# Moving the first token block's output-gate projection into the attention head loop, with the PSUM banks of the score and merge stages and the order of the layer-norm sums rearranged around it

A Trainium2 kernel in raw Bass, reviewed for correctness before it was run.

## The reference

~~~python
import jax, jax.numpy as jnp
from jax import lax
import numpy as np
D_MODEL = 2048
BATCH = 1
SEQ = 512
DEPTH = 1
GLA_HEADS = 4
GLA_KEY_WIDTH = D_MODEL // 2
GLA_VAL_WIDTH = D_MODEL
GLA_DK = GLA_KEY_WIDTH // GLA_HEADS
GLA_DV = GLA_VAL_WIDTH // GLA_HEADS
GLA_GATE_RANK = 16
GLA_GATE_NORMALIZER = 16.0
GLA_CHUNK = 64
CONV_CHANNELS = D_MODEL
CONV_KERNEL = 31
PEER_HEADS = 8
PEER_N_KEYS = 128
PEER_N_EXPERTS = PEER_N_KEYS * PEER_N_KEYS
PEER_DKEY = 256
PEER_HALF = PEER_DKEY // 2
PEER_TOPK = 16
PEER_TOKEN_BLOCK = 128
EPS = 1e-6
IN_SIZES = (GLA_KEY_WIDTH, GLA_KEY_WIDTH, GLA_VAL_WIDTH, GLA_VAL_WIDTH,
            GLA_GATE_RANK, GLA_GATE_RANK, 2 * CONV_CHANNELS, D_MODEL, D_MODEL)
IN_WIDTH = 2 * GLA_KEY_WIDTH + 2 * GLA_VAL_WIDTH + 2 * GLA_GATE_RANK + 2 * CONV_CHANNELS + 2 * D_MODEL
kernel_name = "hybrid_gla_conformer_peer_encoder"
def _rmsnorm(x, g):
    xf = x.astype(jnp.float32)
    y = xf * lax.rsqrt(jnp.mean(xf * xf, axis=-1, keepdims=True) + EPS)
    return (y * g.astype(jnp.float32)).astype(x.dtype)
def _layernorm(x, g, b):
    xf = x.astype(jnp.float32)
    mu = jnp.mean(xf, axis=-1, keepdims=True)
    xc = xf - mu
    y = xc * lax.rsqrt(jnp.mean(xc * xc, axis=-1, keepdims=True) + EPS)
    return (y * g.astype(jnp.float32) + b.astype(jnp.float32)).astype(x.dtype)
def _to_heads(t, n_heads):
    B, S, W = t.shape
    return t.reshape(B, S, n_heads, W // n_heads).transpose(0, 2, 1, 3)
def _gla_scan(q, k, v, log_a, strict):
    B, H, S, dk = q.shape
    dv = v.shape[-1]
    nc = S // GLA_CHUNK
    def chunks(t):
        return jnp.moveaxis(t.reshape(B, H, nc, GLA_CHUNK, t.shape[-1]), 2, 0)
    mask = jnp.tril(jnp.ones((GLA_CHUNK, GLA_CHUNK), bool), -1 if strict else 0)[:, :, None]
    def step(state, inp):
        qc, kc, vc, gc = inp
        b = jnp.cumsum(gc.astype(jnp.float32), axis=2)
        inter = jnp.einsum('bhid,bhde->bhie', qc * jnp.exp(b), state)
        diff = b[:, :, :, None, :] - b[:, :, None, :, :]
        decay = jnp.where(mask, jnp.exp(jnp.where(mask, diff, 0.0)), 0.0)
        scores = jnp.einsum('bhid,bhjd,bhijd->bhij', qc, kc, decay)
        intra = jnp.einsum('bhij,bhje->bhie', scores, vc)
        b_last = b[:, :, -1:, :]
        new_state = (jnp.exp(b_last[:, :, 0, :])[..., None] * state
                     + jnp.einsum('bhjd,bhje->bhde', kc * jnp.exp(b_last - b), vc))
        return new_state, inter + intra
    state0 = jnp.zeros((B, H, dk, dv), jnp.float32)
    _, o = lax.scan(step, state0, (chunks(q), chunks(k), chunks(v), chunks(log_a)))
    return jnp.moveaxis(o, 0, 2).reshape(B, H, S, dv)
def _peer(h, w_q, keys, u_tab, v_tab):
    T, D = h.shape
    def block(hb):
        tb = hb.shape[0]
        q = (hb @ w_q).reshape(tb, PEER_HEADS, 2, PEER_HALF)
        s = jnp.einsum('thcd,hcnd->thcn', q, keys).astype(jnp.float32)
        s_top, i_top = lax.top_k(s, PEER_TOPK)
        cand_s = s_top[:, :, 0, :, None] + s_top[:, :, 1, None, :]
        cand_i = i_top[:, :, 0, :, None] * PEER_N_KEYS + i_top[:, :, 1, None, :]
        cand_s = cand_s.reshape(tb, PEER_HEADS, PEER_TOPK * PEER_TOPK)
        cand_i = cand_i.reshape(tb, PEER_HEADS, PEER_TOPK * PEER_TOPK)
        best_s, best_pos = lax.top_k(cand_s, PEER_TOPK)
        idx = jnp.take_along_axis(cand_i, best_pos, axis=-1)
        gate = jax.nn.softmax(best_s, axis=-1)
        u = jnp.take(u_tab, idx, axis=0)
        act = jax.nn.gelu(jnp.einsum('thkd,td->thk', u, hb).astype(jnp.float32), approximate=False)
        w = (gate * act).astype(hb.dtype)
        return jnp.einsum('thk,thkd->td', w, jnp.take(v_tab, idx, axis=0))
    out = lax.map(block, h.reshape(T // PEER_TOKEN_BLOCK, PEER_TOKEN_BLOCK, D))
    return out.reshape(T, D)
def setup_inputs(seed: int = 0) -> dict:
    key = jax.random.key(seed)
    ks = jax.random.split(key, 24)
    L, D = DEPTH, D_MODEL
    def nrm(k, shape, scale):
        return jax.random.normal(k, shape, jnp.float32) * scale
    return {
        "x": nrm(ks[0], (BATCH, SEQ, D), 1.0),
        "norm1_g": 1.0 + nrm(ks[1], (L, D), 0.02),
        "w_in": nrm(ks[2], (L, D, IN_WIDTH), D ** -0.5),
        "gla_gk_fwd_w": nrm(ks[3], (L, GLA_GATE_RANK, GLA_KEY_WIDTH), GLA_GATE_RANK ** -0.5),
        "gla_gk_fwd_b": nrm(ks[4], (L, GLA_KEY_WIDTH), 0.1),
        "gla_gk_bwd_w": nrm(ks[5], (L, GLA_GATE_RANK, GLA_KEY_WIDTH), GLA_GATE_RANK ** -0.5),
        "gla_gk_bwd_b": nrm(ks[6], (L, GLA_KEY_WIDTH), 0.1),
        "gla_onorm_g": 1.0 + nrm(ks[7], (L, GLA_HEADS, GLA_DV), 0.02),
        "gla_w_o": nrm(ks[8], (L, GLA_VAL_WIDTH, D), GLA_VAL_WIDTH ** -0.5),
        "conv_w": nrm(ks[9], (L, CONV_KERNEL, CONV_CHANNELS), CONV_KERNEL ** -0.5),
        "conv_b": nrm(ks[10], (L, CONV_CHANNELS), 0.01),
        "conv_ln_g": 1.0 + nrm(ks[11], (L, CONV_CHANNELS), 0.02),
        "conv_ln_b": nrm(ks[12], (L, CONV_CHANNELS), 0.01),
        "conv_w_pw2": nrm(ks[13], (L, CONV_CHANNELS, D), CONV_CHANNELS ** -0.5),
        "w_out": nrm(ks[14], (L, D, D), D ** -0.5),
        "norm2_g": 1.0 + nrm(ks[15], (L, D), 0.02),
        "peer_w_q": nrm(ks[16], (L, D, PEER_HEADS * PEER_DKEY), D ** -0.5),
        "peer_keys": nrm(ks[17], (L, PEER_HEADS, 2, PEER_N_KEYS, PEER_HALF), PEER_HALF ** -0.5),
        "peer_u": nrm(ks[18], (L, PEER_N_EXPERTS, D), D ** -0.5),
        "peer_v": nrm(ks[19], (L, PEER_N_EXPERTS, D), PEER_HEADS ** -0.5),
        "final_norm_g": 1.0 + nrm(ks[20], (D,), 0.02),
    }
def reference(x, norm1_g, w_in, gla_gk_fwd_w, gla_gk_fwd_b, gla_gk_bwd_w, gla_gk_bwd_b,
              gla_onorm_g, gla_w_o, conv_w, conv_b, conv_ln_g, conv_ln_b, conv_w_pw2, w_out,
              norm2_g, peer_w_q, peer_keys, peer_u, peer_v, final_norm_g):
    B, S, D = x.shape
    offsets = np.cumsum(IN_SIZES)[:-1].tolist()
    for l in range(DEPTH):
        h = _rmsnorm(x, norm1_g[l])
        proj = h @ w_in[l]
        q, k, v, og, gkf, gkb, glu, ga, gb = jnp.split(proj, offsets, axis=-1)
        qh = _to_heads(q, GLA_HEADS) * (GLA_DK ** -0.5)
        kh = _to_heads(k, GLA_HEADS)
        vh = _to_heads(v, GLA_HEADS)
        log_af = jax.nn.log_sigmoid((gkf @ gla_gk_fwd_w[l] + gla_gk_fwd_b[l]).astype(jnp.float32)) / GLA_GATE_NORMALIZER
        log_ab = jax.nn.log_sigmoid((gkb @ gla_gk_bwd_w[l] + gla_gk_bwd_b[l]).astype(jnp.float32)) / GLA_GATE_NORMALIZER
        o_f = _gla_scan(qh, kh, vh, _to_heads(log_af, GLA_HEADS), False)
        flip = lambda t: jnp.flip(t, axis=2)
        o_b = flip(_gla_scan(flip(qh), flip(kh), flip(vh), flip(_to_heads(log_ab, GLA_HEADS)), True))
        o = (o_f + o_b).transpose(0, 2, 1, 3)
        o = _rmsnorm(o, gla_onorm_g[l])
        o = (o * jax.nn.silu(og.reshape(B, S, GLA_HEADS, GLA_DV))).reshape(B, S, GLA_VAL_WIDTH).astype(x.dtype)
        y_a = o @ gla_w_o[l]
        a_in, a_gate = jnp.split(glu, 2, axis=-1)
        u = a_in * jax.nn.sigmoid(a_gate)
        u = lax.conv_general_dilated(u, conv_w[l][:, None, :], window_strides=(1,),
                                     padding=[(CONV_KERNEL // 2, CONV_KERNEL // 2)],
                                     dimension_numbers=('NWC', 'WIO', 'NWC'),
                                     feature_group_count=CONV_CHANNELS) + conv_b[l]
        u = jax.nn.silu(_layernorm(u, conv_ln_g[l], conv_ln_b[l]))
        y_b = u @ conv_w_pw2[l]
        merged = jax.nn.sigmoid(ga) * y_a + jax.nn.sigmoid(gb) * y_b
        x = x + merged @ w_out[l]
        h2 = _rmsnorm(x, norm2_g[l]).reshape(B * S, D)
        x = x + _peer(h2, peer_w_q[l], peer_keys[l], peer_u[l], peer_v[l]).reshape(B, S, D)
    return _rmsnorm(x, final_norm_g)
_drawn_inputs = setup_inputs
def setup_inputs(seed=0):
    import zlib
    import numpy as np
    out = dict(_drawn_inputs(seed))
    spreads = {}
    factors = {'gla_gk_fwd_b': 3.084,
     'gla_gk_bwd_b': 3.06,
     'gla_onorm_g': 46.358,
     'conv_b': 4.042,
     'conv_ln_g': 40.974,
     'conv_ln_b': 80.518,
     'final_norm_g': 23.715,
     'norm2_g': 15.858}
    for name, (base, spread) in spreads.items():
        noise = np.random.default_rng([zlib.crc32(name.encode()), seed]).standard_normal(out[name].shape)
        drawn = base * np.exp(spread * noise) if base else spread * noise
        out[name] = __import__('jax').numpy.asarray(drawn.astype(out[name].dtype))
    for name, factor in factors.items():
        out[name] = (out[name] * factor).astype(out[name].dtype)
    return out
~~~

## The kernel before

This version passed the check below.

Parts that the change does not touch are left out, as marked.

~~~python
import concourse.bass as bass
from concourse import mybir
from contextlib import ExitStack
import numpy as np
P = 128
F32 = mybir.dt.float32
U32 = mybir.dt.uint32
I32 = mybir.dt.int32
ALU = mybir.AluOpType
ACT = mybir.ActivationFunctionType
AX = mybir.AxisListType
D = 2048
T = 512
KT = D // P
NB = T // P
HEADS = 4
DK = 256
DV = 512
MT = DK // P
RANK = 16
TAPS = 31
PAD = TAPS // 2
EPS = 1e-6
PH = 8
NK = 128
TOP = 16
REF = P // 2
CLAMP = 16.0 * 80.0
LOW = -3.0e38
WQ, WK, WOG, WGLU, WGATE, WGA, WGB = 0, 8, 16, 32, 48, 64, 80
OV, OOG, OGK = 2048, 4096, 6144
R_N1, R_CB, R_LG, R_LB, R_CW = 0, 1, 2, 3, 4
R_GK = R_CW + TAPS
R_N2 = R_GK + 1
ROWS = R_N2 + 1
# ... lines 36 to 38 left out
GL = P + PAD
KEEP = P - PAD
TN = T1 - PAD
TILE = 2048
RING = 4
QUART = KT // 4
HEAD_TILES = 8
SB_GLU0 = HEADS * HEAD_TILES
SB_OG0 = SB_GLU0 + 32
SB_MA0 = SB_OG0 + 16
SB_MB0 = SB_MA0 + 32
SB_OUT0 = SB_MB0 + 32
SB_WQ0 = SB_OUT0 + 16
SB_GLU1 = SB_WQ0 + 2 * PH
SB_OG1 = SB_GLU1 + 4
SB_MA1 = SB_OG1 + 32
# ... lines 55 to 63 left out
UNITS = NB * PH
SIDE = 3 * PH
STEPS = 2 * PH * TOP
SLOTS = 4
TURN_AT = (4, 14, 25, 36, 46, 55, 64, 73, 81)
OG_AT = (4, 7)
IT_AT = (2, 5)
X1_AT = 80
GB_AT = 79
XC_AT, SQUARE_AT = 84, 85
RSTD_AT, ROOT_AT, RECIP_AT = 89, 89, 90
SCALE1_AT, SILU1_AT = 91, 91
PW_AT = 95
# ... lines 77 to 80 left out
FIND_AT = 5
EARLY = {0: 3, 1: 4, 2: 5, 3: 6}
BEHIND_HEAD = {1: 2, 2: 4, 3: 5}
# ... lines 84 to 88 left out
SUMS_FROM = P + 106
COPY_AT = 11
CLOSE_AT, LAST_CLOSE_AT = 0, 1
PARTS_AT = (1, 2, 4, 5, 7, 8, 9, 10)
EXP_AT = 11
GATE_OUT_AT = 12
SCORES_AT = 13
SUMS_AT, ROOTS_AT, SCALE_AT = 9, 12, 14
QUERY_FROM, QUERY_STEP = 4, 4
# ... lines 98 to 111 left out
    def step(self, ins):
        self.mark(ins)
        self.wait()
def hold(eng, sem, value, passed):
    eng.wait_ge(sem, value)
    eng.sem_inc(passed, 1)
def hybrid_block(nc, x, x_t, col_rows, w_in, w_v, w_ga, w_gb, w_gk, gk_f_w, gk_b_w, onorm_g, w_o, w_oq, w_pw2, w_pwq, w_out, norm2_g, w_q,
                 keys, uv_tab, final_g, out):
    def piece(w, at):
        return w[bass.ds(at, 1)].rearrange("a p f -> p (a f)")
    ctx = ExitStack()
    with ctx:
        def sb(name, shape, dt=F32):
            return ctx.enter_context(nc.sbuf_tensor(name, shape, dt))
        def sem(name):
            return ctx.enter_context(nc.semaphore(name))
# ... lines 128 to 139 left out
        YB = KT * T
        YB = KT * T
        RU, MG = YB, YB + 2 * SLOTS * D
        SG = MG + 4096
# ... lines 144 to 162 left out
        o_ = [0]
        def take(*shape):
            n = 1
            for d in shape:
# ... lines 167 to 177 left out
        t_abs = take(T)
        t_l = take(T)
        t_b = take(T)
        t_d = take(T)
        t_e = take(T)
        on = take(2, DV)
        dec = take(4, 4)
        dif = take(4)
        later = take(P)
        reset = take(T)
        gbc_o = take(D)
        gkw = take(DK)
        glow = take(T)
# ... lines 191 to 250 left out
        REST = PH - 1
# ... lines 252 to 274 left out
        HAD = 16 * STEPS // SLOTS
# ... lines 276 to 287 left out
        ps = [ctx.enter_context(nc.psum_tensor(f"bank{n}", [P, 512], F32)) for n in range(8)]
# ... lines 289 to 333 left out
        for name in ("glu0", "m0", "glu1", "ma1", "mb1", "m2"):
            pair[name] = dict(gate=sem(name + "_gate"), sig=sem(name + "_sig"), val=sem(name + "_val"),
                              use=sem(name + "_use"))
        cv0_done = sem("cv0_done")
        cv1_done = sem("cv1_done")
        tap1 = sem("tap1")
        og0 = dict(mm=sem("og0_mm"), sig=sem("og0_sig"), used=sem("og0_used"))
        og1 = dict(mm=sem("og1_mm"), sig=sem("og1_sig"), used=sem("og1_used"))
        ln0, ln1 = ({what: sem(f"ln{n}_{what}")
                     for what in ("sum", "xc", "sq", "ms", "root", "scaled", "act")}
                    for n in range(2))
        ln0["added"] = sem("ln0_added")
        ln1["sq_used"] = sem("ln1_sq_used")
# ... lines 347 to 396 left out
        def w_tile(n):
            return view(wring, (n % RING) * TILE, KT, P)
        def w_quart(n):
            return view(wring, (n % RING) * TILE, QUART, 512)
        def reached(m, first, count):
            at = m * NB * NB + first
            return reach[:, at:at + (count - 1) * (NB + 1) + 1:NB + 1, :]
        def reach_flat(m, first, count):
            at = m * NB * NB + first
            return reach[:, at:at + count, :].rearrange("p b t -> p (b t)")
        def o_bank(c):
            return ps[(4, 5, 0, 1)[c]]
        @block.sync
        def _(sp):
            sp.dma_start(cols[:], col_rows).then_inc(cols_in, 16)
            sp.dma_start(wgk, w_gk).then_inc(wgk_in, 16)
            for c in range(4):
                sp.dma_start(hT[:, 4 * c:4 * c + 4, :], x_t[:, 4 * c:4 * c + 4, :]).then_inc(x_in[c], 16)
            def load(n, i, per, src):
                hold(sp, w_used, i * per + (n + 1), sp_passed)
                sp.dma_start(slot_all(n), src).then_inc(w_in_slot[n % RING], 16)
            def loads(n, i, per, w, at, count):
                for m in range(count):
                    load(n + m, i, per, piece(w, at + m))
            with sp.Fori(0, HEADS) as h:
                loads(0, h, HEAD_TILES, w_in, h * 2 + WQ, 2)
                loads(2, h, HEAD_TILES, w_in, h * 2 + WK, 2)
                loads(4, h, HEAD_TILES, w_v, h * 4, 4)
            def pair_loads(first, w_gate, o_gate, w_val, o_val):
                with sp.Fori(0, KT // 2) as i:
                    loads(first, i, 4, w_gate, i * 2 + o_gate, 2)
                    loads(first + 2, i, 4, w_val, i * 2 + o_val, 2)
            def row_loads(first, w, o):
                with sp.Fori(0, KT // 4) as i:
                    loads(first, i, 4, w, i * 4 + o, 4)
            pair_loads(SB_GLU0, w_in, WGATE, w_in, WGLU)
            row_loads(SB_OG0, w_in, WOG)
            def group_loads(first, w_gate, w_val):
                with sp.Fori(0, KT // 4) as i:
                    loads(first, i, 8, w_gate, i * 4, 4)
                    loads(first + 4, i, 8, w_val, i * 4, 4)
            group_loads(SB_MA0, w_ga, w_oq)
            group_loads(SB_MB0, w_gb, w_pwq)
# ... lines 440 to 467 left out
            for half in range(2):
                part = slice(half * (D // 2), (half + 1) * (D // 2))
                sp.wait_ge(fin_y, NB + 1 + 2 * half)
                sp.dma_start(out_d[NB - 1][:, part], y_last[:, part]).then_inc(out_done, 16)
            sp.wait_ge(out_done, 16 * (NB + 1))
        @block.gpsimd
        def _(pool):
            G = nc.gpsimd
            G.memset(ident[:], 0.0).then_inc(const_step, 1)
            pool.wait_ge(const_step, 1)
            G.affine_select(out=ident[:], in_=ident[:], compare_op=ALU.not_equal, fill=1.0, base=0,
                            pattern=[[-1, P]], channel_multiplier=1).then_inc(consts, 1)
            G.memset(ones_d, 1.0 / D).then_inc(consts, 1)
            G.memset(later, 1.0).then_inc(const_step, 1)
            pool.wait_ge(const_step, 2)
            G.affine_select(out=later, in_=later, compare_op=ALU.is_ge, fill=0.0, base=-1,
# ... lines 484 to 486 left out
            G.memset(reset.rearrange("p (c t) -> p c t", t=P)[:, :, 0:1], 0.0).then_inc(consts, 1)
            G.iota(iota_i, pattern=[[1, TOP]], base=0, channel_multiplier=0).then_inc(const_step, 1)
            pool.wait_ge(const_step, 4)
            G.tensor_copy(iota16[:], iota_i).then_inc(consts, 1)
# ... lines 491 to 514 left out
        def _(act):
            A = nc.scalar.activation
            for c in range(4):
                act.wait_ge(x_in[c], 16)
                A(sq_x[:, 4 * c:4 * c + 2, :], hT[:, 4 * c:4 * c + 2, :], ACT.Square).then_inc(n1_sq, 1)
            act.wait_ge(n1_ms, 1)
            A(rstd_x, rstd_x, ACT.Sqrt).then_inc(n1_root, 1)
            act.dma_start(gbc_o, onorm_g.rearrange("a h e -> a (h e)").broadcast_to([P, D])).then_inc(gbc_in, 16)
            with act.Fori(0, HEADS) as h:
                act.dma_start(gkw[0:RANK, :], gk_f_w[0][:, bass.ds(h * DK, DK)]).then_inc(gkw_in, 16)
                act.dma_start(gkw[32:32 + RANK, :], gk_b_w[0][:, bass.ds(h * DK, DK)]).then_inc(gkw_in, 16)
                for n in range(4):
                    act.wait_ge(q_mm, h * 4 + (n + 1))
                    dst = qT[:, n, :] if n < 2 else kT[:, n - 2, :]
                    A(dst, ps[n][:], ACT.Copy, scale=DK ** -0.5 if n < 2 else 1.0).then_inc(q_ev, 1)
                for u in range(4):
                    fwd = u < 2
# ... lines 532 to 538 left out
                    act.wait_ge(z_dif, h * 4 + (u + 1))
                    A(t_e, t_d, ACT.Exp, scale=1.0 / 16 if fwd else -1.0 / 16).then_inc(z_dec, 1)
                    A(dec[:, u, 0:3], dif[:, 0:3], ACT.Exp, scale=1.0 / 16).then_inc(z_dec, 1)
                    act.wait_ge(z_dec, h * 12 + (3 * u + 2))
                    A(t_d, t_d, ACT.Exp, scale=-1.0 / 16 if fwd else 1.0 / 16).then_inc(z_dec, 1)
                    act.wait_ge(z_qk, h * 4 + (u + 1))
                for b in range(NB):
                    act.wait_ge(v_mm, h * 4 + (b + 1))
                    A(v_tok[:, b, :], ps[b][:], ACT.Copy).then_inc(v_ev, 1)
                for j in range(NB):
                    act.wait_ge(sc_mm, h * 4 + (j + 1))
                    A(pair_w[:, j, :], ps[4 + j][:], ACT.Copy).then_inc(sc_ev, 1)
                def ot_out(c):
                    act.wait_ge(ot_tr, h * 4 + (c + 1))
                    A(oT[:, bass.ds(h * 4, 4), c * P:c * P + P],
                      ps[6 + c % 2][:].rearrange("p (m t) -> p m t", t=P), ACT.Copy).then_inc(ot_ev, 1)
                for c in range(NB):
                    act.wait_ge(o_mm, h * 4 + (c + 1))
                    if c:
                        act.wait_ge(o_sum, h * 4 + c)
                    A(t_abs, o_bank(c)[:], ACT.Square, accum_out=small[:, 16 + c:17 + c]).then_inc(o_sum, 1)
                    act.wait_ge(o_ms, h * 4 + (c + 1))
                    A(small[:, 24 + c:25 + c], small[:, 20 + c:21 + c], ACT.Sqrt).then_inc(o_root, 1)
                    if c:
                        ot_out(c - 1)
                ot_out(NB - 1)
            def two(bank, w):
                return ps[bank][:, 0:2 * w].rearrange("p (m t) -> p m t", t=w)
            def gates0(name, dst, w, base=0):
                p = pair[name]
                with act.Fori(0, KT // 4) as i:
                    for m in range(2):
                        act.wait_ge(p["gate"], i * 2 + (base + m + 1))
                        act.wait_ge(p["use"], i * 2 + (base + m + 1))
                        A(dst[:, m], two(4 + 2 * m, w), ACT.Sigmoid).then_inc(p["sig"], 1)
            gates0("glu0", sig0, GL)
            act.dma_start(gbc2, norm2_g.broadcast_to([P, D])).then_inc(gbc_in, 16)
            act.dma_start(keysT, keys.rearrange("p (h n) -> p h n", n=NK)).then_inc(keys_in, 16)
            def og0_silu(n):
                act.wait_ge(og0["mm"], n + 1)
                A(ps[n][:, 0:2 * P], ps[n][:, 0:2 * P], ACT.Silu).then_inc(og0["sig"], 1)
            def group_gate0(n):
                p = pair["m0"]
                act.wait_ge(p["gate"], n + 1)
                act.wait_ge(p["use"], n + 1)
                A(sigm0[:, n % 2, :], ps[4 + 2 * (n % 2)][:], ACT.Sigmoid).then_inc(p["sig"], 1)
            for n in range(8):
                og0_silu(n)
            for g in range(4):
                act.wait_ge(ln0["xc"], g + 1)
                A(sq0[:, 4 * g:4 * g + 4, :], cv[:, 4 * g:4 * g + 4, 0:P], ACT.Square).then_inc(ln0["sq"], 1)
            group_gate0(0)
            act.wait_ge(ln0["ms"], 1)
            A(root0, rstd0, ACT.Sqrt).then_inc(ln0["root"], 1)
            def ln_out(ln, t, lo, hi):
                A(cv[:, t, lo:hi], cv[:, t, lo:hi], ACT.Silu, bias=cols[:, t, R_LB:R_LB + 1],
                  scale=cols[:, t, R_LG:R_LG + 1]).then_inc(ln["act"], 1)
            for t in range(KT):
                act.wait_ge(ln0["scaled"], t // 4 + 1)
                ln_out(ln0, t, 0, P)
            for n in range(1, 4):
                group_gate0(n)
            act.wait_ge(pair["m0"]["use"], 2 + 4)
            act.dma_start(block_of(x2, 0), by_tile(x_d[0])).then_inc(x_in[0], 16)
            for n in range(4, 8):
                group_gate0(n)
            for g in range(4):
                act.wait_ge(mg0_tr, g + 1)
                A(mgT0[:, 4 * g:4 * g + 4, :], by_tile(ps[2 + g][:]), ACT.Copy).then_inc(mg0_ev, 1)
            def norm2_sum(b, sq):
                A(sq, block_of(x2, b), ACT.Square, accum_out=small[:, 32 + b:33 + b]).then_inc(n2_sum, 1)
            def norm2_root(b):
                act.wait_ge(n2_ms, b + 1)
                A(small[:, 40 + b:41 + b], small[:, 36 + b:37 + b], ACT.Sqrt).then_inc(n2_root, 1)
            def norm2_out(b):
                for g in range(4):
# ... lines 615 to 634 left out
            def expert(U, k, dots=dotted, ahead=0):
# ... lines 636 to 638 left out
                act.wait_ge(act_done, U * TOP + (k + 1))
                A(act_w[:, one], act_g[:, one], ACT.Copy, scale=gate_all[:, bass.ds(U, 1), k]).then_inc(w_ready, 1)
            for h in range(PH):
                if h == 0:
# ... lines 643 to 651 left out
            def glu1_gates(j):
                p = pair["glu1"]
                for m in range(2):
                    act.wait_ge(p["gate"], 2 * j + m + 1)
                    act.wait_ge(p["use"], 2 * j + m + 1)
                    A(sig1[:, m, 0:TN], ps[m][:, 0:TN], ACT.Sigmoid).then_inc(p["sig"], 1)
            def first_taps(j):
                act.wait_ge(pair["glu1"]["use"], 2 * j + 4)
# ... lines 660 to 663 left out
            def og1_silu(j, s):
                for m in range(2):
                    act.wait_ge(og1["mm"], 4 * j + 2 * s + m + 1)
                    bank = ps[4 + 2 * s + m][:, 0:T1]
                    A(bank, bank, ACT.Silu).then_inc(og1["sig"], 1)
            def ma1_gates(q):
                p = pair["ma1"]
                act.wait_ge(p["gate"], q + 1)
                act.wait_ge(p["use"], q + 2)
                A(sigm1, two(6 - 2 * (q % 2), P), ACT.Sigmoid).then_inc(p["sig"], 1)
            def mb1_gates(n):
                p = pair["mb1"]
                act.wait_ge(p["gate"], n + 1)
                A(sgb1[:, 2 * n:2 * n + 2, :], two(4 + n % 4, P), ACT.Sigmoid).then_inc(p["sig"], 1)
            def gates2(n):
                p = pair["m2"]
                act.wait_ge(p["gate"], n + 1)
                act.wait_ge(p["use"], n + 2)
                A(sigm2, two(4 + 2 * (n % 2), T2), ACT.Sigmoid).then_inc(p["sig"], 1)
            def beside(s):
                for j in range(8):
# ... lines 685 to 828 left out
        def _(dve):
            V = nc.vector
# ... lines 831 to 853 left out
            dve.wait_ge(n1_mm, 1)
            V.tensor_scalar(rstd_x, ps[0][:], EPS, None, ALU.add).then_inc(n1_ms, 1)
            dve.wait_ge(n1_root, 1)
            chain.step(V.reciprocal(rstd_x, rstd_x))
# ... lines 858 to 867 left out
            with dve.Fori(0, HEADS) as h:
# ... lines 869 to 909 left out
                        if lag < 3:
                            chain.step(ins)
                        else:
                            ins.then_inc(z_reach, 1)
                for j in range(NB):
                    hold(dve, sc_ev, h * 4 + (j + 1), dve_passed)
                    V.copy_predicated(pair_w[:, j, j * P:j * P + P], later.bitcast(U32), ps[j][:, 0:P])\
                        .then_inc(sc_done, 1)
                for c in range(NB):
                    dve.wait_ge(o_sum, h * 4 + (c + 1))
                    mean_square(20 + c, 16 + c, DV).then_inc(o_ms, 1)
                    dve.wait_ge(o_root, h * 4 + (c + 1))
                    chain.step(inverse(28 + c, 24 + c))
                    if c >= 2:
                        dve.wait_ge(ot_tr, h * 4 + (c - 1))
                    V.scalar_tensor_tensor(on[:, c % 2, :], o_bank(c)[:], small[:, 28 + c:29 + c],
                                           gbc_o[:, bass.ds(h * DV, DV)], ALU.mult, ALU.mult).then_inc(o_norm, 1)
                chain.leave()
            def by_two(bank, w):
                return ps[bank][:, 0:2 * w].rearrange("p (m t) -> p m t", t=w)
            chain.step(V.memset(upad0, 0.0))
            p = pair["glu0"]
            with dve.Fori(0, KT // 4) as i:
                chain.enter()
                for m in range(2):
                    dve.wait_ge(p["val"], i * 2 + (m + 1))
                    dve.wait_ge(p["sig"], i * 2 + (m + 1))
                    V.tensor_tensor(upad0[:, :, PAD:PAD + GL], by_two(5 + 2 * m, GL), sig0[:, m], ALU.mult)\
                        .then_inc(p["use"], 1)
# ... lines 939 to 953 left out
                                chain.mark(ins)
                            else:
                                ins.then_inc(cv0_done, 1)
                                chain.wait()
                    dve.wait_ge(cv0_done, i * 4 + (2 * m + 2))
                chain.leave()
            def og0_scale(n):
                dve.wait_ge(og0["sig"], n + 1)
                dst = oT[:, 2 * n:2 * n + 2, 0:P]
                V.tensor_tensor(dst, by_two(n, P), dst, ALU.mult).then_inc(og0["used"], 1)
            def add_tiles(first):
                chain.step(V.tensor_tensor(sq0[:, 0:8, :], first[:, 0:8], first[:, 8:16], ALU.add))
                chain.step(V.tensor_tensor(sq0[:, 0:4, :], sq0[:, 0:4, :], sq0[:, 4:8, :], ALU.add))
                chain.step(V.tensor_tensor(sq0[:, 0:2, :], sq0[:, 0:2, :], sq0[:, 2:4, :], ALU.add))
                V.tensor_tensor(sq0[:, 0, :], sq0[:, 0, :], sq0[:, 1, :], ALU.add).then_inc(ln0["added"], 1)
            def merge0(n):
                p = pair["m0"]
                dve.wait_ge(p["val"], n + 1)
                dve.wait_ge(p["sig"], n + 1)
                V.tensor_tensor(tmp0 if n >= 4 else mg0[:, n, :], ps[5 + 2 * (n % 2)][:], sigm0[:, n % 2, :], ALU.mult)\
                    .then_inc(p["use"], 1)
                dve.wait_ge(p["use"], n + 3)
                if n >= 4:
                    V.tensor_tensor(mg0[:, n - 4, :], tmp0, mg0[:, n - 4, :], ALU.add).then_inc(mg0_done, 1)
                    dve.wait_ge(mg0_done, n - 3)
            add_tiles(cv[:, :, 0:P])
            for n in range(8):
                og0_scale(n)
            dve.wait_ge(ln0["sum"], 1)
            for g in range(4):
                dst = cv[:, 4 * g:4 * g + 4, 0:P]
                V.tensor_tensor(dst, dst, ps[0][:, 0:P].unsqueeze(1).broadcast_to([P, 4, P]), ALU.subtract)\
                    .then_inc(ln0["xc"], 1)
            dve.wait_ge(ln0["sq"], 4)
            add_tiles(sq0)
            merge0(0)
            dve.wait_ge(ln0["sum"], 2)
            V.tensor_scalar(rstd0, ps[1][:, 0:P], EPS, None, ALU.add).then_inc(ln0["ms"], 1)
            dve.wait_ge(ln0["root"], 1)
            V.reciprocal(rstd0, root0).then_inc(ln0["ms"], 1)
            dve.wait_ge(ln0["ms"], 2)
            for g in range(4):
                dst = cv[:, 4 * g:4 * g + 4, 0:P]
                V.tensor_tensor(dst, dst, rstd0.unsqueeze(1).broadcast_to([P, 4, P]), ALU.mult)\
                    .then_inc(ln0["scaled"], 1)
            for n in range(1, 8):
                merge0(n)
            dve.wait_ge(x_in[0], 32)
            for g in range(4):
                dve.wait_ge(out0["mm"], g + 1)
                dst = x2[:, 4 * g:4 * g + 4, 0:P]
                V.tensor_tensor(dst, by_tile(ps[g % 2][:]), dst, ALU.add).then_inc(out0["free"], 1)
# ... lines 1006 to 1036 left out
            def topk_parts(first, count, nb, scores, w, place_in):
# ... lines 1038 to 1072 left out
                def softmax():
# ... lines 1074 to 1076 left out
                    chain.step(V.tensor_tensor(place_in(gate_all), ee,
                                               es.unsqueeze(2).broadcast_to([P, nb, TOP]), ALU.mult))
                def part(f, *a):
                    return lambda: f(*a)
                return ([part(f, b) for b in range(nb) for f in (halves, pairs_of)]
# ... lines 1082 to 1371 left out
        def _(pe):
            M = nc.tensor.matmul
            def transposes(banks_first, n_banks, src, done, ready):
                for g in range(n_banks):
# ... lines 1376 to 1379 left out
                    last.then_inc(done, 1)
            def tile_ready(n, i=None, per=0):
                if i is None:
                    pe.wait_ge(w_in_slot[n % RING], 16 * (n // RING + 1))
# ... lines 1384 to 1405 left out
            gate_ranks(3)
            def project(slot, act_in, bank, lo=0, hi=T, at=0, normed=None):
                for k in range(KT):
                    if normed:
                        pe.wait_ge(normed, k + 1)
                    last = M(ps[bank][:, at:at + hi - lo], w_tile(slot)[:, k, :], act_in[:, k, lo:hi],
                             start=k == 0, stop=k == KT - 1)
                    if k == 0:
                        last.then_inc(w_used, 1)
                return last
            def scores(h, j):
                def part(bank, lo, hi, d, moving):
                    for m in range(MT):
                        last = M(ps[bank][:, lo:hi], km[:, d, m, j * P:j * P + P], moving(m),
                                 start=m == 0, stop=m == MT - 1)
                    return last
                part(4 + j, j * P, T, 0, lambda m: reach_flat(m, NB * j + j, NB - j))
                if j:
                    part(4 + j, 0, j * P, 1, lambda m: reach_flat(m, NB * j, j))
                pe.wait_ge(v_ev, h * 4 + (j + 1))
                part(j, 0, P, 1, lambda m: q_back[:, m, j * P:j * P + P]).then_inc(sc_mm, 1)
            def heads_out(h, c):
                pe.wait_ge(o_norm, h * 4 + (c + 1))
                if c >= 2:
                    pe.wait_ge(ot_ev, h * 4 + (c - 1))
                for q in range(4):
                    last = nc.tensor.transpose(ps[6 + c % 2][:, q * P:q * P + P],
                                               on[:, c % 2, q * P:q * P + P], ident[:])
                last.then_inc(ot_tr, 1)
            for h in range(HEADS):
                for n in range(2 * MT):
                    tile_ready(n, h, HEAD_TILES)
                    project(n, hT, n, normed=n1_done if h + n == 0 else None).then_inc(q_mm, 1)
                    if h and n == 0:
                        heads_out(h - 1, NB - 1)
# ... lines 1441 to 1444 left out
                for u in range(4):
                    rank = slice(32 * (u // 2), 32 * (u // 2) + RANK)
                    M(ps[4 + u][:], gkw[rank, (u % 2) * P:(u % 2) * P + P], glow[rank, :],
                      start=True, stop=True).then_inc(z_mm, 1)
                pe.wait_ge(q_ev, h * 4 + 4)
                for s in range(4):
                    tile_ready(4 + s, h, HEAD_TILES)
                    for k in range(QUART):
                        kk = s * QUART + k
                        for b in range(NB):
                            last = M(ps[b][:], hT[:, kk, b * P:b * P + P], w_quart(s)[:, k, :],
                                     start=kk == 0, stop=kk == KT - 1)
                            if k == 0 and b == 0:
                                last.then_inc(w_used, 1)
                            if kk == KT - 1:
                                last.then_inc(v_mm, 1)
                pe.wait_ge(z_qk, h * 4 + 4)
                pe.wait_ge(z_reach, h * 4 + 4)
                for j in range(NB):
                    scores(h, j)
                for c in range(NB):
                    for j in range(NB):
                        if c == 0:
# ... lines 1468 to 1474 left out
            pe.wait_ge(ot_ev, HEADS * 4)
            def two_tiles(first, i, per, act_in, bank, lo, hi):
                for m in range(2):
                    tile_ready(first + m, i, per)
                    last = project(first + m, act_in, bank, lo, hi, m * (hi - lo))
                return last
            def pairs(name, first, val_in, lo, hi, base=0):
                p = pair[name]
                with pe.Fori(0, KT // 4) as i:
                    for m in range(2):
                        pe.wait_ge(p["use"], i * 2 + (base + m + 1))
                        two_tiles(first + 4 * m, i, 8, hT, 4 + 2 * m, lo, hi).then_inc(p["gate"], 1)
                        two_tiles(first + 4 * m + 2, i, 8, val_in, 5 + 2 * m, lo, hi).then_inc(p["val"], 1)
            pairs("glu0", SB_GLU0, hT, 0, GL)
            for n in range(8):
                if n == 4:
                    pe.wait_ge(pair["glu0"]["use"], 2 + 8)
                two_tiles(SB_OG0 + 2 * n, None, 0, hT, n, 0, P).then_inc(og0["mm"], 1)
            pe.wait_ge(og0["used"], 1)
            pe.wait_ge(ln0["added"], 1)
            M(ps[0][:, 0:P], ones_d, sq0[:, 0, :], start=True, stop=True).then_inc(ln0["sum"], 1)
            def columns(first, i, per, tokens, bank):
                for s in range(4):
                    tile_ready(first + s, i, per)
                    for k in range(QUART):
                        kk = s * QUART + k
                        last = M(ps[bank][:], tokens[:, kk, 0:P], w_quart(s)[:, k, :],
                                 start=kk == 0, stop=kk == KT - 1)
                        if k == 0:
                            last.then_inc(w_used, 1)
                return last
            def groups0(first, val_in, base):
                p = pair["m0"]
                for n in range(4):
                    m = n % 2
                    pe.wait_ge(p["use"], base + n + 1)
                    columns(first + 8 * n, None, 0, hT, 4 + 2 * m).then_inc(p["gate"], 1)
                    columns(first + 8 * n + 4, None, 0, val_in, 5 + 2 * m).then_inc(p["val"], 1)
                    if base + n == 0:
                        pe.wait_ge(ln0["added"], 2)
                        M(ps[1][:, 0:P], ones_d, sq0[:, 0, :], start=True, stop=True).then_inc(ln0["sum"], 1)
            pe.wait_ge(og0["used"], 8)
            groups0(SB_MA0, oT, 0)
            pe.wait_ge(ln0["act"], KT)
            groups0(SB_MB0, cv, 4)
            def merged_turn(g):
                pe.wait_ge(mg0_done, g + 1)
                for q in range(4):
                    last = nc.tensor.transpose(ps[2 + g][:, q * P:q * P + P], mg0[:, g, q * P:q * P + P], ident[:])
                last.then_inc(mg0_tr, 1)
            for g in range(4):
                merged_turn(g)
            def project_out(i, first, lhs, nb, bank0, out, ready=None):
                for g in range(2):
                    for s in range(4):
# ... lines 1530 to 1532 left out
                        for k in range(QUART):
                            kk = s * QUART + k
                            for b in range(nb):
# ... lines 1536 to 1539 left out
                                if k == 0 and b == 0:
                                    last.then_inc(w_used, 1)
                                if kk == KT - 1:
                                    last.then_inc(out["mm"], 1)
            def norm2_turn(b):
                pe.wait_ge(n2_h, b + 1)
# ... lines 1546 to 1562 left out
            def out0_group(g):
                for s in range(4):
# ... lines 1565 to 1567 left out
                    for k in range(QUART):
# ... lines 1569 to 1573 left out
                        if k == 0:
                            last.then_inc(w_used, 1)
                last.then_inc(out0["mm"], 1)
            def sums_turn(g):
                pe.wait_ge(out0["free"], 2 + g + 1)
# ... lines 1579 to 1581 left out
            def first_query(c, lo, hi):
                for k in range(lo, hi):
# ... lines 1584 to 1586 left out
                    if k == (KT - 4 if c else 0):
                        last.then_inc(w_used, 1)
                return last
            for g in range(4):
# ... lines 1591 to 1608 left out
            def glu1(first, i, per, before, j):
                p = pair["glu1"]
                for m in range(2):
                    pe.wait_ge(p["use"], j * 2 + (2 * before + m + 1))
                    tile_ready(first + m, i, per)
                    project(first + m, hT, m, P + PAD, T).then_inc(p["gate"], 1)
                for m in range(2):
                    tile_ready(first + 2 + m, i, per)
                    project(first + 2 + m, hT, 2 + m, P + PAD, T).then_inc(p["val"], 1)
            def ma1(first, i, per, a, count):
                p = pair["ma1"]
# ... lines 1620 to 1655 left out
            with pe.Fori(0, KT // 4) as i:
                for m in range(2):
                    pe.wait_ge(pair["mb1"]["use"], i * 2 + (m + 1))
                    two_tiles(SB_PW1 + 2 * m, i, 4, cv, 2 + m, P, 2 * P).then_inc(pair["mb1"]["val"], 1)
            pe.wait_ge(mg1_done, 8)
            pe.wait_ge(pair["mb1"]["sig"], 8)
            with pe.Fori(0, 2) as i:
                project_out(i, SB_OUT1, lambda kk, b: mgT1[:, kk, :], 1, 4, out1)
# ... lines 1664 to 1683 left out
            for s in range(SUMS_FROM, STEPS):
                pe.wait_ge(diag1_ready, s - SUMS_FROM + 1)
                for q in range(4):
                    last = M(ps[4 + q][:], diag1[:, s % SLOTS, :], slot_of(s)[:, D + q * 512:D + q * 512 + 512],
                             start=s == SUMS_FROM, stop=s == STEPS - 1)
                last.then_inc(uv_used if s >= STEPS - SLOTS else row_used, 1)
                if s == QUERY2_AT:
                    head_scores(2 * PH, 0, NB2, qh2)
                first = (s - QUERY2_AT - 1) * QUERY_STEP
                if 0 <= first < 2 * KT:
                    for step in range(first, first + QUERY_STEP):
# ... lines 1695 to 1699 left out
                        if kk == 0:
                            last.then_inc(w_used, 1)
                        if kk == KT - 1:
                            last.then_inc(pq_mm, 1)
                if s == STEPS - TOP + SCORES_AT:
                    head_scores(2 * PH + 1, 0, NB2, qh2)
            def residual(b, bank):
                for q in range(4):
                    M(ps[bank + q][:], ident[:], x2[:, 4 * q:4 * q + 4, b * P:b * P + P], start=True, stop=False)
            def products(i, heads):
                for m in range(2):
                    for k in range(TOP):
# ... lines 1712 to 1720 left out
                        if 0 <= first < 2 * KT:
                            for step in range(first, first + QUERY_STEP):
# ... lines 1723 to 1727 left out
                                if kk == 0:
                                    last.then_inc(w_used, 1)
                                if kk == KT - 1:
                                    last.then_inc(pq_mm, 1)
# ... lines 1732 to 1748 left out
                        last.then_inc(uv_used, 1)
            pe.wait_ge(s_ev, 2 * 3 * PH)
            residual(3, 0)
            with pe.Fori(0, (UNITS - SIDE) // 2 - 1) as i:
                last_products(i, False)
            last_products((UNITS - SIDE) // 2 - 1, True)
_INS = ["x", "x_t", "col_rows", "w_in", "w_v", "w_ga", "w_gb", "w_gk", "gla_gk_fwd_w", "gla_gk_bwd_w", "gla_onorm_g",
        "gla_w_o", "w_o_quarters", "conv_w_pw2", "w_pw2_quarters", "w_out", "norm2_g", "peer_w_q", "peer_keys", "peer_uv", "final_norm_g"]
def in_tiles(w):
    n = w.shape[1] // P
    return np.ascontiguousarray(w.reshape(KT, P, n, P).transpose(2, 1, 0, 3)).reshape(n, P, KT * P)
def in_quarters(w):
    n = w.shape[1] // 512
    return np.ascontiguousarray(w.reshape(4, QUART, P, n, 512).transpose(3, 0, 2, 1, 4)).reshape(4 * n, P, QUART * 512)
def laid_out(inputs):
    w_in = inputs["w_in"][0]
    out = dict(inputs)
    out["w_in"] = in_tiles(np.concatenate([w_in[:, :OV], w_in[:, OOG:OGK], w_in[:, OGK + 2 * RANK:]], axis=1))
    out["w_v"] = in_quarters(w_in[:, OV:OOG])
    ga = OGK + 2 * RANK + 2 * D
    out["w_ga"] = in_quarters(w_in[:, ga:ga + D])
    out["w_gb"] = in_quarters(w_in[:, ga + D:])
    out["w_o_quarters"] = in_quarters(inputs["gla_w_o"][0])
    out["w_pw2_quarters"] = in_quarters(inputs["conv_w_pw2"][0])
    out["peer_keys"] = inputs["peer_keys"][0].transpose(3, 0, 1, 2).reshape(P, 2 * PH * NK)
    gk = w_in[:, OGK:OGK + 2 * RANK].reshape(KT, P, 2, RANK).transpose(1, 0, 2, 3)
# ... lines 1775 to 1785 left out
def kernel(**inputs):
# ... lines 1787 to 1793 left out
    for name in _INS:
        a = np.ascontiguousarray(inputs[name])
        arrays["in_" + name] = a
        args.append(nc.dram_tensor("in_" + name, a.shape, mb.dt.from_np(a.dtype), kind="ExternalInput").ap())
    out = nc.dram_tensor("out_0", (1, T, D), mb.dt.float32, kind="ExternalOutput").ap()
# ... lines 1799 to 1802 left out
~~~

## The change

The output gate of tokens 0 to 127 used to be a separate phase after the first GLU: sixteen weight tiles, eight two-tile projections, a Silu in PSUM and a multiply on the transposed `oT`. The change computes it per head, token-major. After V, four quarter tiles of `w_og` accumulate into bank 0, ScalarE writes the Silu to `sog`, and VectorE multiplies it into `on[:, 0, :]` before the transpose. The diagonal score blocks rotate by one bank so that bank 0 is needed last. The first merge group moves to banks 2 and 3 so that it can start while the GLU banks drain, with the layer-norm sums placed among the groups.

~~~diff
--- before.py
+++ after.py
@@ -41,12 +41,11 @@
 TN = T1 - PAD
 TILE = 2048
 RING = 4
 QUART = KT // 4
-HEAD_TILES = 8
+HEAD_TILES = 12
 SB_GLU0 = HEADS * HEAD_TILES
-SB_OG0 = SB_GLU0 + 32
-SB_MA0 = SB_OG0 + 16
+SB_MA0 = SB_GLU0 + 32
 SB_MB0 = SB_MA0 + 32
 SB_OUT0 = SB_MB0 + 32
 SB_WQ0 = SB_OUT0 + 16
 SB_GLU1 = SB_WQ0 + 2 * PH
@@ -114,9 +113,9 @@
         self.wait()
 def hold(eng, sem, value, passed):
     eng.wait_ge(sem, value)
     eng.sem_inc(passed, 1)
-def hybrid_block(nc, x, x_t, col_rows, w_in, w_v, w_ga, w_gb, w_gk, gk_f_w, gk_b_w, onorm_g, w_o, w_oq, w_pw2, w_pwq, w_out, norm2_g, w_q,
+def hybrid_block(nc, x, x_t, col_rows, w_in, w_v, w_og, w_ga, w_gb, w_gk, gk_f_w, gk_b_w, onorm_g, w_o, w_oq, w_pw2, w_pwq, w_out, norm2_g, w_q,
                  keys, uv_tab, final_g, out):
     def piece(w, at):
         return w[bass.ds(at, 1)].rearrange("a p f -> p (a f)")
     ctx = ExitStack()
@@ -180,8 +179,9 @@
         t_b = take(T)
         t_d = take(T)
         t_e = take(T)
         on = take(2, DV)
+        sog = take(DV)
         dec = take(4, 4)
         dif = take(4)
         later = take(P)
         reset = take(T)
@@ -336,9 +336,10 @@
                               use=sem(name + "_use"))
         cv0_done = sem("cv0_done")
         cv1_done = sem("cv1_done")
         tap1 = sem("tap1")
-        og0 = dict(mm=sem("og0_mm"), sig=sem("og0_sig"), used=sem("og0_used"))
+        og0_mm = sem("og0_mm")
+        og0_silu = sem("og0_silu")
         og1 = dict(mm=sem("og1_mm"), sig=sem("og1_sig"), used=sem("og1_used"))
         ln0, ln1 = ({what: sem(f"ln{n}_{what}")
                      for what in ("sum", "xc", "sq", "ms", "root", "scaled", "act")}
                     for n in range(2))
@@ -403,8 +404,10 @@
             return reach[:, at:at + (count - 1) * (NB + 1) + 1:NB + 1, :]
         def reach_flat(m, first, count):
             at = m * NB * NB + first
             return reach[:, at:at + count, :].rearrange("p b t -> p (b t)")
+        def group_bank(n):
+            return 4 + 2 * (n % 2) if n else 2
         def o_bank(c):
             return ps[(4, 5, 0, 1)[c]]
         @block.sync
         def _(sp):
@@ -421,17 +424,17 @@
             with sp.Fori(0, HEADS) as h:
                 loads(0, h, HEAD_TILES, w_in, h * 2 + WQ, 2)
                 loads(2, h, HEAD_TILES, w_in, h * 2 + WK, 2)
                 loads(4, h, HEAD_TILES, w_v, h * 4, 4)
+                loads(8, h, HEAD_TILES, w_og, h * 4, 4)
             def pair_loads(first, w_gate, o_gate, w_val, o_val):
                 with sp.Fori(0, KT // 2) as i:
                     loads(first, i, 4, w_gate, i * 2 + o_gate, 2)
                     loads(first + 2, i, 4, w_val, i * 2 + o_val, 2)
             def row_loads(first, w, o):
                 with sp.Fori(0, KT // 4) as i:
                     loads(first, i, 4, w, i * 4 + o, 4)
             pair_loads(SB_GLU0, w_in, WGATE, w_in, WGLU)
-            row_loads(SB_OG0, w_in, WOG)
             def group_loads(first, w_gate, w_val):
                 with sp.Fori(0, KT // 4) as i:
                     loads(first, i, 8, w_gate, i * 4, 4)
                     loads(first + 4, i, 8, w_val, i * 4, 4)
@@ -544,8 +547,10 @@
                     act.wait_ge(z_qk, h * 4 + (u + 1))
                 for b in range(NB):
                     act.wait_ge(v_mm, h * 4 + (b + 1))
                     A(v_tok[:, b, :], ps[b][:], ACT.Copy).then_inc(v_ev, 1)
+                act.wait_ge(og0_mm, h + 1)
+                A(sog, ps[0][:], ACT.Silu).then_inc(og0_silu, 1)
                 for j in range(NB):
                     act.wait_ge(sc_mm, h * 4 + (j + 1))
                     A(pair_w[:, j, :], ps[4 + j][:], ACT.Copy).then_inc(sc_ev, 1)
                 def ot_out(c):
@@ -573,31 +578,27 @@
                         A(dst[:, m], two(4 + 2 * m, w), ACT.Sigmoid).then_inc(p["sig"], 1)
             gates0("glu0", sig0, GL)
             act.dma_start(gbc2, norm2_g.broadcast_to([P, D])).then_inc(gbc_in, 16)
             act.dma_start(keysT, keys.rearrange("p (h n) -> p h n", n=NK)).then_inc(keys_in, 16)
-            def og0_silu(n):
-                act.wait_ge(og0["mm"], n + 1)
-                A(ps[n][:, 0:2 * P], ps[n][:, 0:2 * P], ACT.Silu).then_inc(og0["sig"], 1)
             def group_gate0(n):
                 p = pair["m0"]
                 act.wait_ge(p["gate"], n + 1)
                 act.wait_ge(p["use"], n + 1)
-                A(sigm0[:, n % 2, :], ps[4 + 2 * (n % 2)][:], ACT.Sigmoid).then_inc(p["sig"], 1)
-            for n in range(8):
-                og0_silu(n)
+                A(sigm0[:, n % 2, :], ps[group_bank(n)][:], ACT.Sigmoid).then_inc(p["sig"], 1)
             for g in range(4):
                 act.wait_ge(ln0["xc"], g + 1)
                 A(sq0[:, 4 * g:4 * g + 4, :], cv[:, 4 * g:4 * g + 4, 0:P], ACT.Square).then_inc(ln0["sq"], 1)
             group_gate0(0)
+            group_gate0(1)
             act.wait_ge(ln0["ms"], 1)
             A(root0, rstd0, ACT.Sqrt).then_inc(ln0["root"], 1)
             def ln_out(ln, t, lo, hi):
                 A(cv[:, t, lo:hi], cv[:, t, lo:hi], ACT.Silu, bias=cols[:, t, R_LB:R_LB + 1],
                   scale=cols[:, t, R_LG:R_LG + 1]).then_inc(ln["act"], 1)
             for t in range(KT):
                 act.wait_ge(ln0["scaled"], t // 4 + 1)
                 ln_out(ln0, t, 0, P)
-            for n in range(1, 4):
+            for n in range(2, 4):
                 group_gate0(n)
             act.wait_ge(pair["m0"]["use"], 2 + 4)
             act.dma_start(block_of(x2, 0), by_tile(x_d[0])).then_inc(x_in[0], 16)
             for n in range(4, 8):
@@ -912,19 +913,24 @@
                         else:
                             ins.then_inc(z_reach, 1)
                 for j in range(NB):
                     hold(dve, sc_ev, h * 4 + (j + 1), dve_passed)
-                    V.copy_predicated(pair_w[:, j, j * P:j * P + P], later.bitcast(U32), ps[j][:, 0:P])\
+                    V.copy_predicated(pair_w[:, j, j * P:j * P + P], later.bitcast(U32), ps[(j + 1) % NB][:, 0:P])\
                         .then_inc(sc_done, 1)
                 for c in range(NB):
                     dve.wait_ge(o_sum, h * 4 + (c + 1))
                     mean_square(20 + c, 16 + c, DV).then_inc(o_ms, 1)
                     dve.wait_ge(o_root, h * 4 + (c + 1))
                     chain.step(inverse(28 + c, 24 + c))
                     if c >= 2:
                         dve.wait_ge(ot_tr, h * 4 + (c - 1))
-                    V.scalar_tensor_tensor(on[:, c % 2, :], o_bank(c)[:], small[:, 28 + c:29 + c],
-                                           gbc_o[:, bass.ds(h * DV, DV)], ALU.mult, ALU.mult).then_inc(o_norm, 1)
+                    normed = V.scalar_tensor_tensor(on[:, c % 2, :], o_bank(c)[:], small[:, 28 + c:29 + c],
+                                                    gbc_o[:, bass.ds(h * DV, DV)], ALU.mult, ALU.mult)
+                    if c == 0:
+                        chain.step(normed)
+                        dve.wait_ge(og0_silu, h + 1)
+                        normed = V.tensor_tensor(on[:, 0, :], on[:, 0, :], sog, ALU.mult)
+                    normed.then_inc(o_norm, 1)
                 chain.leave()
             def by_two(bank, w):
                 return ps[bank][:, 0:2 * w].rearrange("p (m t) -> p m t", t=w)
             chain.step(V.memset(upad0, 0.0))
@@ -956,12 +962,8 @@
                                 ins.then_inc(cv0_done, 1)
                                 chain.wait()
                     dve.wait_ge(cv0_done, i * 4 + (2 * m + 2))
                 chain.leave()
-            def og0_scale(n):
-                dve.wait_ge(og0["sig"], n + 1)
-                dst = oT[:, 2 * n:2 * n + 2, 0:P]
-                V.tensor_tensor(dst, by_two(n, P), dst, ALU.mult).then_inc(og0["used"], 1)
             def add_tiles(first):
                 chain.step(V.tensor_tensor(sq0[:, 0:8, :], first[:, 0:8], first[:, 8:16], ALU.add))
                 chain.step(V.tensor_tensor(sq0[:, 0:4, :], sq0[:, 0:4, :], sq0[:, 4:8, :], ALU.add))
                 chain.step(V.tensor_tensor(sq0[:, 0:2, :], sq0[:, 0:2, :], sq0[:, 2:4, :], ALU.add))
@@ -969,25 +971,24 @@
             def merge0(n):
                 p = pair["m0"]
                 dve.wait_ge(p["val"], n + 1)
                 dve.wait_ge(p["sig"], n + 1)
-                V.tensor_tensor(tmp0 if n >= 4 else mg0[:, n, :], ps[5 + 2 * (n % 2)][:], sigm0[:, n % 2, :], ALU.mult)\
+                V.tensor_tensor(tmp0 if n >= 4 else mg0[:, n, :], ps[group_bank(n) + 1][:], sigm0[:, n % 2, :], ALU.mult)\
                     .then_inc(p["use"], 1)
                 dve.wait_ge(p["use"], n + 3)
                 if n >= 4:
                     V.tensor_tensor(mg0[:, n - 4, :], tmp0, mg0[:, n - 4, :], ALU.add).then_inc(mg0_done, 1)
                     dve.wait_ge(mg0_done, n - 3)
             add_tiles(cv[:, :, 0:P])
-            for n in range(8):
-                og0_scale(n)
             dve.wait_ge(ln0["sum"], 1)
             for g in range(4):
                 dst = cv[:, 4 * g:4 * g + 4, 0:P]
                 V.tensor_tensor(dst, dst, ps[0][:, 0:P].unsqueeze(1).broadcast_to([P, 4, P]), ALU.subtract)\
                     .then_inc(ln0["xc"], 1)
             dve.wait_ge(ln0["sq"], 4)
             add_tiles(sq0)
             merge0(0)
+            merge0(1)
             dve.wait_ge(ln0["sum"], 2)
             V.tensor_scalar(rstd0, ps[1][:, 0:P], EPS, None, ALU.add).then_inc(ln0["ms"], 1)
             dve.wait_ge(ln0["root"], 1)
             V.reciprocal(rstd0, root0).then_inc(ln0["ms"], 1)
@@ -995,9 +996,9 @@
             for g in range(4):
                 dst = cv[:, 4 * g:4 * g + 4, 0:P]
                 V.tensor_tensor(dst, dst, rstd0.unsqueeze(1).broadcast_to([P, 4, P]), ALU.mult)\
                     .then_inc(ln0["scaled"], 1)
-            for n in range(1, 8):
+            for n in range(2, 8):
                 merge0(n)
             dve.wait_ge(x_in[0], 32)
             for g in range(4):
                 dve.wait_ge(out0["mm"], g + 1)
@@ -1421,10 +1422,13 @@
                     return last
                 part(4 + j, j * P, T, 0, lambda m: reach_flat(m, NB * j + j, NB - j))
                 if j:
                     part(4 + j, 0, j * P, 1, lambda m: reach_flat(m, NB * j, j))
-                pe.wait_ge(v_ev, h * 4 + (j + 1))
-                part(j, 0, P, 1, lambda m: q_back[:, m, j * P:j * P + P]).then_inc(sc_mm, 1)
+                if j < NB - 1:
+                    pe.wait_ge(v_ev, h * 4 + (j + 2))
+                else:
+                    pe.wait_ge(og0_silu, h + 1)
+                part((j + 1) % NB, 0, P, 1, lambda m: q_back[:, m, j * P:j * P + P]).then_inc(sc_mm, 1)
             def heads_out(h, c):
                 pe.wait_ge(o_norm, h * 4 + (c + 1))
                 if c >= 2:
                     pe.wait_ge(ot_ev, h * 4 + (c - 1))
@@ -1457,8 +1461,18 @@
                             if k == 0 and b == 0:
                                 last.then_inc(w_used, 1)
                             if kk == KT - 1:
                                 last.then_inc(v_mm, 1)
+                pe.wait_ge(v_ev, h * 4 + 1)
+                for s in range(4):
+                    tile_ready(8 + s, h, HEAD_TILES)
+                    for k in range(QUART):
+                        kk = s * QUART + k
+                        last = M(ps[0][:], hT[:, kk, 0:P], w_quart(8 + s)[:, k, :],
+                                 start=kk == 0, stop=kk == KT - 1)
+                        if k == 0:
+                            last.then_inc(w_used, 1)
+                last.then_inc(og0_mm, 1)
                 pe.wait_ge(z_qk, h * 4 + 4)
                 pe.wait_ge(z_reach, h * 4 + 4)
                 for j in range(NB):
                     scores(h, j)
@@ -1485,15 +1499,8 @@
                         pe.wait_ge(p["use"], i * 2 + (base + m + 1))
                         two_tiles(first + 4 * m, i, 8, hT, 4 + 2 * m, lo, hi).then_inc(p["gate"], 1)
                         two_tiles(first + 4 * m + 2, i, 8, val_in, 5 + 2 * m, lo, hi).then_inc(p["val"], 1)
             pairs("glu0", SB_GLU0, hT, 0, GL)
-            for n in range(8):
-                if n == 4:
-                    pe.wait_ge(pair["glu0"]["use"], 2 + 8)
-                two_tiles(SB_OG0 + 2 * n, None, 0, hT, n, 0, P).then_inc(og0["mm"], 1)
-            pe.wait_ge(og0["used"], 1)
-            pe.wait_ge(ln0["added"], 1)
-            M(ps[0][:, 0:P], ones_d, sq0[:, 0, :], start=True, stop=True).then_inc(ln0["sum"], 1)
             def columns(first, i, per, tokens, bank):
                 for s in range(4):
                     tile_ready(first + s, i, per)
                     for k in range(QUART):
@@ -1505,16 +1512,21 @@
                 return last
             def groups0(first, val_in, base):
                 p = pair["m0"]
                 for n in range(4):
-                    m = n % 2
-                    pe.wait_ge(p["use"], base + n + 1)
-                    columns(first + 8 * n, None, 0, hT, 4 + 2 * m).then_inc(p["gate"], 1)
-                    columns(first + 8 * n + 4, None, 0, val_in, 5 + 2 * m).then_inc(p["val"], 1)
-                    if base + n == 0:
+                    bank = group_bank(base + n)
+                    if 0 < base + n < 3:
+                        pe.wait_ge(pair["glu0"]["use"], 2 + 8)
+                    if base + n >= 3:
+                        pe.wait_ge(p["use"], base + n + 1)
+                    columns(first + 8 * n, None, 0, hT, bank).then_inc(p["gate"], 1)
+                    if base + n == 2:
                         pe.wait_ge(ln0["added"], 2)
                         M(ps[1][:, 0:P], ones_d, sq0[:, 0, :], start=True, stop=True).then_inc(ln0["sum"], 1)
-            pe.wait_ge(og0["used"], 8)
+                    columns(first + 8 * n + 4, None, 0, val_in, bank + 1).then_inc(p["val"], 1)
+                    if base + n == 1:
+                        pe.wait_ge(ln0["added"], 1)
+                        M(ps[0][:, 0:P], ones_d, sq0[:, 0, :], start=True, stop=True).then_inc(ln0["sum"], 1)
             groups0(SB_MA0, oT, 0)
             pe.wait_ge(ln0["act"], KT)
             groups0(SB_MB0, cv, 4)
             def merged_turn(g):
@@ -1751,9 +1763,9 @@
             residual(3, 0)
             with pe.Fori(0, (UNITS - SIDE) // 2 - 1) as i:
                 last_products(i, False)
             last_products((UNITS - SIDE) // 2 - 1, True)
-_INS = ["x", "x_t", "col_rows", "w_in", "w_v", "w_ga", "w_gb", "w_gk", "gla_gk_fwd_w", "gla_gk_bwd_w", "gla_onorm_g",
+_INS = ["x", "x_t", "col_rows", "w_in", "w_v", "w_og", "w_ga", "w_gb", "w_gk", "gla_gk_fwd_w", "gla_gk_bwd_w", "gla_onorm_g",
         "gla_w_o", "w_o_quarters", "conv_w_pw2", "w_pw2_quarters", "w_out", "norm2_g", "peer_w_q", "peer_keys", "peer_uv", "final_norm_g"]
 def in_tiles(w):
     n = w.shape[1] // P
     return np.ascontiguousarray(w.reshape(KT, P, n, P).transpose(2, 1, 0, 3)).reshape(n, P, KT * P)
@@ -1764,8 +1776,9 @@
     w_in = inputs["w_in"][0]
     out = dict(inputs)
     out["w_in"] = in_tiles(np.concatenate([w_in[:, :OV], w_in[:, OOG:OGK], w_in[:, OGK + 2 * RANK:]], axis=1))
     out["w_v"] = in_quarters(w_in[:, OV:OOG])
+    out["w_og"] = in_quarters(w_in[:, OOG:OGK])
     ga = OGK + 2 * RANK + 2 * D
     out["w_ga"] = in_quarters(w_in[:, ga:ga + D])
     out["w_gb"] = in_quarters(w_in[:, ga + D:])
     out["w_o_quarters"] = in_quarters(inputs["gla_w_o"][0])
~~~

## The check

The check is the build for the chip, then a run in the instruction-level simulator with its race detector on. The run must end, and the outputs must be finite and agree with the reference within bounds. The ways it can end:

A. it passes
B. a data race: two accesses to the same memory (SBUF, PSUM or DRAM) that nothing orders, a PSUM bank conflict among them
C. a semaphore race: a wait that different increments can meet, or an increment or clear that is not ordered with a wait and can change what the wait sees
D. deadlock or hang: instructions wait on each other for ever, whether the build finds the cycle, the simulator stops, or the run times out
E. NaN or inf turns up in an output or on the way
F. wrong values: finite, but they differ from the reference by more than the check allows
G. a read of memory that was never written or still holds another tile's data, or an access out of bounds
H. the build refuses the kernel: no space, an operand or instruction that the hardware rules do not allow, or a check of the builder such as low-precision accumulation
I. the chip stops the program with an error

## The review, before the run

**Weight ring.** The tile count is unchanged. Sixteen og tiles leave the old phase and 4 × 4 enter the head loop. `SB_GLU0` becomes 48 and `SB_MA0` is still 80. SP loads q2, k2, v4, og4 per head and PE consumes them in that order. `HEAD_TILES = 12` is a multiple of `RING`, so tile `8 + s` sits in slot `s` on every trip. Each og tile raises `w_used` once, at `k == 0`.

**Layout of `w_og`.** `in_quarters` puts column group h, quarter s at piece `h * 4 + s`. `loads(8, h, HEAD_TILES, w_og, h * 4, 4)` reads exactly that, and group h is head h's 512 value columns. The argument order matches `_INS`.

**Bank 0 in a head.**
- V block 0 is written, then copied out by ScalarE. PE waits `v_ev >= h*4+1` before og.
- Silu reads it after `og0_mm >= h+1`.
- Score j=3 writes it after `og0_silu >= h+1`, and `copy_predicated` reads it.
- o(c=2) overwrites it. It is protected by the `sc_done` wait under `if c == 0`, in omitted lines.

**Banks 1 to 3.** Scores j=0,1,2 wait `v_ev` at h*4+2, +3, +4, matching banks 1, 2, 3. The last of these also covers all of `v_tok` for the output product. VectorE reads `ps[(j + 1) % NB]`, the same rotation.

**`sog` and `on`.** The next head's Silu write follows `ot_out(0)`, which waits `ot_tr`. That is behind PE's wait on `o_norm`, now raised by the multiply, so the read is finished. `chain.step(normed)` orders the in-place multiply after the normalisation. The Silu wait is already met by then. c=2 rewrites `on[:, 0]` after `ot_tr`.

**Head-loop deadlock.** PE's og needs only the first `v_ev` and its weights. ScalarE evacuates all of V before waiting for `og0_mm`. No cycle.

**Merge groups.** `group_bank` gives 2, 6, 4, 6, 4, 6, 4, 6, and all three engines use the global index.
- Group 0 writes banks 2 and 3 with no wait. Their last readers were predicated copies j=1,2 of head 3, already passed, and GLU0 uses only banks 4 to 7.
- Groups 1 and 2 wait GLU0 `use >= 10`, which is 2 initial plus 8.
- Group 3 reuses bank 6 after `use >= 4`, meaning merges 0 and 1. Group 4 needs 5, which is merge 2. Both are exact.
- `sigm0` has two buffers. Gates 0 and 1 pass on the initial 2, and gate 2 needs 3.
- `merged_turn` on banks 4 and 5 waits for merges 6 and 7.

**Layer-norm order.** PE does groups 0 and 1, sum 1, gate 2, waits `added >= 2`, does sum 2, value 2, then waits for merge 1. VectorE does subtract, second `add_tiles`, merges 0 and 1, then waits for sum 2. ScalarE does squares, gates 0 and 1, then the root. Each wait is fed by work placed earlier on the other engine. Banks 0 and 1 are free after `ot_ev` reaches 16.

**Read of `oT`.** Its gate is now applied before the transpose, so `ot_ev >= HEADS * 4` suffices. The x2 load still waits for merge 3.

**Numerics.** Same factors in fp32, multiplied before instead of after an exact transpose. The Silu reads all 512 written columns.

**Least trusted place.** `sog = take(DV)` adds 512 floats per partition to a hand-laid arena and shifts `dec` through `glow`. The overlays and capacity are in omitted lines. The moved buffers are used only inside the head phase, and later ScalarE writes are behind `ot_ev`. A capacity failure or an overlap with a start-up buffer cannot be fully excluded. A leftover reference to the deleted `og0` dict would also stop the build.

Chances: A 0.78, B 0.07, C 0.02, D 0.03, E 0.01, F 0.03, G 0.02, H 0.04, I 0.00.

Forecast: A

## The result

The version passed the check. It also gave the right result on a Trainium2 chip.

## Why

The version passed the simulator with its race detector on, and its result was right on a chip. No run with a part left out is shown, so the slips below are reasoned from the code and marked "not run".

**Bank 0 inside a head.** V block 0, the gate projection, the Silu read and the last diagonal score share it in turn. PE waits `pe.wait_ge(v_ev, h * 4 + 1)` before the gate matmuls. ScalarE waits `act.wait_ge(og0_mm, h + 1)`. Of the scores only j=3 uses bank 0, behind `pe.wait_ge(og0_silu, h + 1)`; the output block c=2 takes it after that. Both new semaphores rise once per head, which matches the `h + 1` waits.

The rotation had to move the `v_ev` threshold with it: a score j below 3 writes its diagonal block to bank j+1, so it waits for j+2. Keeping j+1 would have let PE write a bank before its V copy was known to be finished (not run). VectorE's `ps[(j + 1) % NB]` had to rotate too, or the mask would have merged another block's scores, or for j=0 whatever bank 0 then held (not run).

**The in-place gate.** `chain.step(normed)` stands between the normalisation and the multiply on `on[:, 0, :]`. The Trainium skill's "VectorE: DVE Perf Modes" says that a Vector instruction reading what the one before it wrote is not made safe by the engine's order. `o_norm` is now raised by the multiply for c=0, so the transpose cannot take the ungated value. The same increment protects `sog`: the next head's Silu stands after `ot_out(0)`, which waits for that transpose.

**GLU banks into merge groups.** Formerly `pe.wait_ge(og0["used"], 8)` stood before the groups, and the gate phase had already waited for the GLU. With that phase gone, `p["use"]` alone would not protect banks 6 and 7: it starts at 2, so a wait for 2 at group 1 is met at once. The new `pe.wait_ge(pair["glu0"]["use"], 2 + 8)` at groups 1 and 2 restores the order. Without it at group 1, PE could write banks 6 and 7 while ScalarE or VectorE still read them (not run).

Group 0 needs no such wait, because `group_bank(0)` is 2 and GLU0 uses only banks 4 to 7. Group 3 returns to bank 6 at `use >= 4`, which is 2 plus merges 0 and 1. Group 4 returns to bank 4 at 5, which adds merge 2.

**Order of the two layer-norm sums.** In PE's code sum 1 ends group 1, and sum 2 lies inside group 2, between gate and value. On VectorE the second `add_tiles` comes after the subtraction, which waits for sum 1. So PE has already issued sum 1 when it waits for `added >= 2`.

Had sum 2 stayed at its old place after group 0, PE would stand at `added >= 2`, with sum 1 further down its own code. VectorE would stand at `ln0["sum"] >= 1`, before the `add_tiles` that PE needs. Neither could move (not run). Merges 0 and 1 stand before VectorE's wait for sum 2 and from PE need only groups 0 and 1, whose matmuls precede sum 2 there.

**Weights.** Sixteen tiles left one phase and four entered each of four heads, so `SB_MA0` remains 80. With 12 tiles per head and a ring of 4, tile `8 + s` lies in slot `s` on every trip.

**Not settled.** The arena's overlays, the chain helper's counting and the `sc_done` wait are in left-out lines. That they hold follows from the pass, not from the text. Whether the change saves time is not shown.

## On a chip

This version's result was right on a Trainium2 chip, but how many chip runs that was, and with what engine timing, is not shown. The Trainium skill's "PSUM — Partial Sum Buffer" says that two engines in one bank and quadrant at once raise an error or give wrong data, so the bank hand-overs need the semaphores in the code and cannot rest on timing alone.

## The review in hindsight

The forecast was right. The deciding steps were the counted bank hand-overs, "Groups 1 and 2 wait GLU0 `use >= 10`, which is 2 initial plus 8", and the layer-norm walk, "Each wait is fed by work placed earlier on the other engine". Together they close the two faults this change most invited: writing a GLU bank too early, and a cycle between the two sums.

One statement was too strong. "The moved buffers are used only inside the head phase" does not fit `later` and `reset`, which Pool writes at start-up, nor `gbc_o`, which a DMA fills before the head loop. All three stand after `sog` in the arena. The review's later sentence about a start-up buffer partly takes this back, and the left-out lines did not allow more.

The chances also sit a little apart from the text: the arena was named the least trusted place, yet the largest share after A went to a race, though an overlap in the arena could itself end as one.

## What to carry to other kernels

When a phase is removed, list every wait it contained and ask which later bank or buffer use relied on it; a per-group semaphore that starts above zero may be met at once and protect nothing. When work moves between phases, place each wait and its producer in code order on every engine, and look for a wait that precedes what feeds it. When bank numbers rotate, change the writer, the reader and the wait threshold together.
